# A change to a kernel

A Trainium2 kernel in Tile. Each change is traced through the code before it is run; then its result is given, and at the end why.

## The inputs

From the reference program:

~~~python
D_MODEL = 1024
BATCH = 1
SEQ = 1024
DEPTH = 1
GRID_W = 64
CTX_LEN = 256
N_HEADS = 8
HEAD_DIM = 64
ATTN_W = N_HEADS * HEAD_DIM
WIN_ROWS_MAX = 8
WIN_COLS = 16
FOURIER_GROUPS = 4
FOURIER_GROUP_DIM = 64
FOURIER_W = FOURIER_GROUPS * FOURIER_GROUP_DIM
CONV_W = 256
CONV_K = 31
N_BRANCHES = 3
NORM_EPS = 1e-6
IN_SIZES = (ATTN_W,) * 4 + (FOURIER_W,) * 2 + (CONV_W,) * 3 + (D_MODEL,) * N_BRANCHES
IN_W = sum(IN_SIZES)
kernel_name = 'hybrid_natten_fourier_conformer_prefix_block'
_drawn_inputs = setup_inputs
def setup_inputs(seed: int = 0) -> dict:
    key = jax.random.key(seed)
    ks = jax.random.split(key, 20)
    def nrm(k, shape, s):
        return jax.random.normal(k, shape, jnp.float32) * s
    return {
        'x': nrm(ks[0], (BATCH, SEQ, D_MODEL), 1.0),
        'c': nrm(ks[1], (BATCH, D_MODEL), 1.0),
        'ctx': nrm(ks[2], (BATCH, CTX_LEN, D_MODEL), 1.0),
        'c_ctx': nrm(ks[3], (D_MODEL,), 1.0),
        'w_mod': nrm(ks[4], (DEPTH, D_MODEL, 3 * D_MODEL), 0.5 * D_MODEL ** -0.5),
        'b_mod': nrm(ks[5], (DEPTH, 3 * D_MODEL), 0.01),
        'g_pre': 1.0 + nrm(ks[6], (DEPTH, D_MODEL), 0.02),
        'g_post': 1.0 + nrm(ks[7], (DEPTH, D_MODEL), 0.02),
        'w_in': nrm(ks[8], (DEPTH, D_MODEL, IN_W), D_MODEL ** -0.5),
        'rpb': nrm(ks[9], (DEPTH, N_HEADS, 2 * WIN_ROWS_MAX - 1, 2 * WIN_COLS - 1), 0.5),
        'w_four': nrm(ks[10], (DEPTH, FOURIER_W, FOURIER_W), FOURIER_W ** -0.5),
        'conv_dw': nrm(ks[11], (DEPTH, CONV_K, CONV_W), CONV_K ** -0.5),
        'conv_db': nrm(ks[12], (DEPTH, CONV_W), 0.01),
        'conv_ln_g': 1.0 + nrm(ks[13], (DEPTH, CONV_W), 0.02),
        'conv_ln_b': nrm(ks[14], (DEPTH, CONV_W), 0.01),
        'w_pw': nrm(ks[15], (DEPTH, CONV_W, CONV_W), CONV_W ** -0.5),
        'p_attn': nrm(ks[16], (DEPTH, ATTN_W, D_MODEL), ATTN_W ** -0.5),
        'p_four': nrm(ks[17], (DEPTH, FOURIER_W, D_MODEL), FOURIER_W ** -0.5),
        'p_conv': nrm(ks[18], (DEPTH, CONV_W, D_MODEL), CONV_W ** -0.5),
        'w_out': nrm(ks[19], (DEPTH, D_MODEL, D_MODEL), D_MODEL ** -0.5),
    }
def setup_inputs(seed=0):
    import zlib
    import numpy as np
    out = dict(_drawn_inputs(seed))
    spreads = {}
    factors = {'b_mod': 5.172,
     'g_pre': 6.523,
     'g_post': 25.982,
     'rpb': 5.323,
     'conv_db': 50.985,
     'conv_ln_g': 39.654,
     'conv_ln_b': 64.0}
    for name, (base, spread) in spreads.items():
        noise = np.random.default_rng([zlib.crc32(name.encode()), seed]).standard_normal(out[name].shape)
        drawn = base * np.exp(spread * noise) if base else spread * noise
        out[name] = jnp.asarray(drawn.astype(out[name].dtype))
    for name, factor in factors.items():
        out[name] = (out[name] * factor).astype(out[name].dtype)
    return out
~~~

## The kernel

This version passes the check below. Parts that the changes do not touch are left out, as marked.

~~~python
import math
from contextlib import ExitStack
import numpy as np
import concourse.bass as bass
import concourse.tile as tile
from concourse import mybir
from concourse._compat import with_exitstack
from concourse.masks import make_identity
F32 = mybir.dt.float32
F32R = mybir.dt.float32r
BF16 = mybir.dt.bfloat16
AF = mybir.ActivationFunctionType
ALU = mybir.AluOpType
PSUM = bass.MemoryType.PSUM
DRAM = bass.MemoryType.DRAM
P = 128
D = 1024
T = 1024
TC = 256
KT = D // P
EPS = 1e-6
NEG = -1.0e30
GW = 64
ROWS = T // GW
# ... lines 25 to 32 left out
COL_BSH, COL_BSC, COL_GPRE, COL_C, COL_DB, COL_LG, COL_LB, COL_DW = 0, 8, 16, 24, 32, 34, 36, 38
NCOL = COL_DW + 2 * CONV_K
def dap(ap, offset, dims):
    return bass.AP(tensor=ap.tensor, offset=ap.offset + offset, ap=dims)
# ... lines 37 to 39 left out
def block_kernel(ctx: ExitStack, tc: tile.TileContext, x, ctxt, cvec, cctx, wmodt, wgate,
                 rows2, cols, w_in, rpbp, w_four, w_pw, pst, w_out, masks, bdc, bds, dcos, dsin, out):
    nc = tc.nc
    pe, act, dve, pool, sp = nc.tensor, nc.scalar, nc.vector, nc.gpsimd, nc.sync
    def after(later, earlier):
        tc.add_manual_dep(later.ins, earlier.ins.name,
                          mybir.DependencyInfo(mybir.DependencyClass.NoSync, mybir.DependencyReason.DATA),
                          reason="issue order")
    def pools(stack, **kw):
        return stack.enter_context(tc.tile_pool(reuse_waits="tile", **kw))
    dpool = ctx.enter_context(tc.tile_pool(name="dpool", bufs=1, space=DRAM))
    vd = dpool.tile([T + TC, D], F32, name="vd")
# ... lines 52 to 57 stand in the diff
    hp = pools(hstack, name="hp", bufs=1)
    colt = cst.tile([P, NCOL], F32, name="colt")
    sp.dma_start(colt, cols)
    ident = cst.tile([P, P], F32, name="ident")
    make_identity(nc, ident)
    mhalf = cst.tile([P, 1], F32, name="mhalf")
    pool.memset(mhalf, -0.5)
    ones = cst.tile([P, P], F32, name="ones")
    pool.memset(ones, 1.0)
    hb = cst.tile([P, 4], F32, name="hb")
# ... lines 68 to 73 stand in the diff
    held = []
    state = {"raw": 0, "spl": 0}
    def wreq(ap, k, n, parts=1, lo=None):
        wq.append([ap, k, n, None, None, None, parts, lo])
        return len(wq) - 1
    def emit_raw(i):
        while state["raw"] <= min(i, len(wq) - 1):
            e = wq[state["raw"]]
            t = wp.tile([P, e[1], e[2]], F32, tag="raw", bufs=2, name=f"raw{state['raw']}")
            sp.dma_start(t, e[0])
            e[3] = t
            state["raw"] += 1
    def emit_split(i):
        while state["spl"] <= min(i, len(wq) - 1):
            j = state["spl"]
            emit_raw(j)
            e = wq[j]
# ... lines 91 to 98 stand in the diff
                for op, prev in zip(ops, held):
                    after(op, prev)
            state["spl"] += 1
    def wget(i):
        emit_split(i)
        emit_raw(i + 1)
        emit_split(i + 1)
        emit_raw(i + 2)
        return wq[i][4], wq[i][5]
    def wcol(c0, parts=1):
        return wreq(w_in[:, c0:c0 + P].rearrange("(k p) c -> p k c", p=P), KT, P, parts)
    def mm3(ps, wh, wl, mh, ml, start, stop, **kw):
        pe.matmul(ps, wh, mh, start=start, stop=False, **kw)
        pe.matmul(ps, wh, ml, start=False, stop=False, **kw)
        pe.matmul(ps, wl, mh, start=False, stop=stop, **kw)
    def tokens_half(pm, wh, wl, half):
        ps = pm.tile([P, 512], F32, tag="m", name="ps")
        s = slice(half * 512, half * 512 + 512)
        for k in range(KT):
            mm3(ps, wh[:, k], wl[:, k], hh[k][:, s], hl[k][:, s], k == 0, k == KT - 1)
# ... lines 119 to 122 left out
        ps = None
# ... lines 124 to 127 left out
    def wv(ch, kk):
        return wreq(w_in[kk * 512:(kk + 1) * 512, V0 + ch * 256:V0 + ch * 256 + 256]
                    .rearrange("(k p) c -> p k c", p=P), 4, 256, 2)
    def wdft(m, ch):
        return wreq(m[:, ch * 256:(ch + 1) * 256].rearrange("(k p) c -> p k c", p=P), 4, 256, 2)
    i_s = [[0, 0, 0] for _ in range(8)]
# ... lines 134 to 149 left out
    plan = [["s0", "s1", "q1", "s2"], ["k2", "g0", "q2", "s3"], ["k3", "g1", "q3", "s4"],
            ["g2", "s5", "g3", "s6"]]
    for what in sum(plan, []) + ["s7"]:
        n = int(what[1])
        if what[0] == "k":
            i_k[n] = wcol(K0 + n * P)
        elif what[0] == "q":
            i_q[n] = wcol(Q0 + n * P)
        elif what[0] == "g":
            i_ga[n] = wcol(GA0 + n * P)
        else:
            i_s[n][2] = wcol(SC0 + n * P)
    i_f = [wcol(SF0 + d * P) for d in (4, 5)]
    pairs = []
# ... lines 164 to 173 stand in the diff
    pz = pools(stm, name="pz", bufs=2)
    pst0 = pools(st, name="pst0", bufs=2, space=PSUM)
    ps0 = pools(st, name="ps0", bufs=1, space=PSUM)
    sman = ExitStack()
    sman.enter_context(tc.manual_schedule(engines={
        mybir.EngineType.PE, mybir.EngineType.Activation, mybir.EngineType.DVE, mybir.EngineType.Pool,
        mybir.EngineType.SP}))
    H = (slice(0, 512), slice(512, 1024))
    def wide(tag, name):
        return wp.tile([P, KT, P], F32, tag=tag, name=name).rearrange("p k c -> p (k c)")
    def row_load(src, tag):
        r = wide("wlo", f"sr_{tag}")[0:1]
        sp.dma_start(r, src)
        return r, p0.tile([P, D], F32, name=f"sb_{tag}")
    def row_act(b, h, ps):
        act.activation(b[:, H[h]], ps, AF.Tanh, scale=0.5)
    def row_end(b, h, ps):
        dve.scalar_tensor_tensor(out=b[:, H[h]], in0=b[:, H[h]], scalar=1.0, in1=ps, op0=ALU.add, op1=ALU.mult)
    def row_half(r, b, h):
        ps = pst0.tile([P, 512], F32, tag="tp", name="ps")
        pe.matmul(ps, ones[0:1, :], r[:, H[h]], start=True, stop=True)
# ... lines 195 to 197 left out
    def load_mod(kt):
        wts[kt] = []
        for s in range(2):
            if kt < 5:
                t = pz.tile([P, D], F32, tag="wmod", name="wt", bufs=NB)
            else:
                t = p0.tile([P, D], F32, tag=f"x{2 * (kt - 5) + s}", name="wt")
            sp.dma_start(t, wmodt[s * D + kt * P:s * D + (kt + 1) * P, :])
            wts[kt].append(t)
    def modulation(kt, row, av, sv, which=(0, 1)):
        m = pz.tile([P, 1], F32, tag="mm", name="m")
        for s in which:
            jk = pz.tile([P, D], F32, tag="junk", name="jk", bufs=1)
            dve.tensor_tensor_reduce(out=jk, in0=wts[kt][s], in1=row, scale=0.5,
                                     scalar=colt[:, 8 * s + kt:8 * s + kt + 1],
                                     op0=ALU.mult, op1=ALU.add, accum_out=m if s else sv[:, kt:kt + 1])
        if 1 in which:
            dve.scalar_tensor_tensor(out=av[:, kt:kt + 1], in0=m, scalar=1.0,
                                     in1=colt[:, COL_GPRE + kt:COL_GPRE + kt + 1], op0=ALU.add, op1=ALU.mult)
    def norm_load(src, i, pl):
        xt = pl.tile([P, D], F32, tag=f"x{i}", name=f"x{i}")
        sp.dma_start(xt, src[i * P:(i + 1) * P, :])
        return xt
    def norm_scale(xt, pl, jp, jtag, eng=None):
        jk = jp.tile([P, D], F32, tag=jtag, name="sq", bufs=1)
        ms = pl.tile([P, 1], F32, tag="ms", name="ms", bufs=3)
        if eng is dve:
            dve.tensor_tensor_reduce(out=jk, in0=xt, in1=xt, scale=1.0 / D, scalar=EPS, op0=ALU.mult,
                                     op1=ALU.add, accum_out=ms)
        else:
            ss = pl.tile([P, 1], F32, tag="ss", name="ss", bufs=3)
            act.activation(jk, xt, AF.Square, accum_out=ss)
            dve.tensor_scalar(out=ms, in0=ss, scalar1=1.0 / D, scalar2=EPS, op0=ALU.mult, op1=ALU.add)
        rs = pl.tile([P, 1], F32, tag="rs", name="rs", bufs=3)
        pool.tensor_tensor(out=rs, in0=ms, in1=mhalf, op=ALU.pow)
        return lambda: dve.tensor_scalar(out=xt, in0=xt, scalar1=rs, scalar2=None, op0=ALU.mult)
    av = cst.tile([P, KT], F32, name="av")
    sv = cst.tile([P, KT], F32, name="sv")
    avc = cst.tile([P, KT], F32, name="avc")
    svc = cst.tile([P, KT], F32, name="svc")
    NB, XK = 11, (4, 5, 6)
    w0 = {}
    c_ps = [[ps0.tile([P, 512], F32, name=f"c{c}_{h}") for h in range(2)] for c in range(3)]
    def w0_load(k):
        w0[k] = [pz.tile([P, 384], F32, tag="w0r", name="wr", bufs=3)]
        sp.dma_start(w0[k][0], w_in[k * P:(k + 1) * P, CA0:CA0 + 384])
    def w0_split(k):
        w0[k] += [pz.tile([P, 384], F32R, tag=f"w0{x}", name=f"w0{x}", bufs=3) for x in "hl"]
        split(*w0[k])
    xT = {}
    def turn(k, h):
        tp = pst0.tile([P, 512], F32, tag="tp", name="tp")
        for i in range(4):
            pe.transpose(tp[:, i * P:(i + 1) * P], xts[h * 4 + i][:, k * P:(k + 1) * P], ident)
        if h == 0:
            if k < 6:
                xT[k] = wide(("raw", "whi", "wlo")[k // 2], f"xT{k}")
            elif k == 6:
                xT[k] = p0.tile([P, D], F32, tag="sq", name="xT6", bufs=1)
            else:
                xT[k] = pz.tile([P, D], F32, tag="wmod", name="xT7", bufs=NB)
        act.copy(xT[k][:, H[h]], tp)
    h32s = {}
    def h_mod(k, h, eng):
        t = h32s[k, h] = pz.tile([P, 512], F32, tag="h32", name="h32", bufs=3)
        src = xT[k][:, H[h]]
        if eng is act:
            act.activation(t, src, AF.Identity, scale=av[:, k:k + 1], bias=sv[:, k:k + 1])
        else:
            dve.tensor_scalar(out=t, in0=src, scalar1=av[:, k:k + 1], scalar2=sv[:, k:k + 1],
                              op0=ALU.mult, op1=ALU.add)
    def h_split(k, h, eng=None):
        split(h32s.pop((k, h)), hh[k][:, H[h]], hl[k][:, H[h]], eng)
    def h_part(k, h, eng=None, meng=act):
        h_mod(k, h, meng)
        h_split(k, h, eng)
    def c_part(k, h):
        _, wh, wl = w0[k]
        for lo in range(2):
            for c in range(3):
                cs = slice(c * P, (c + 1) * P)
                if lo:
                    pe.matmul(c_ps[c][h], wh[:, cs], hl[k][:, H[h]], start=False, stop=k == KT - 1)
                else:
                    pe.matmul(c_ps[c][h], wh[:, cs], hh[k][:, H[h]], start=k == 0, stop=False)
                    pe.matmul(c_ps[c][h], wl[:, cs], hh[k][:, H[h]], start=False, stop=False)
    crow, xrow = row_load(cvec, "c"), row_load(cctx, "x")
    xts = [norm_load(x, i, p0) for i in range(4)]
    load_mod(0)
    w0_load(0)
    xts += [norm_load(x, i, p0) for i in range(4, 8)]
# ... lines 289 to 293 left out
    def scales(i, eng=None):
        return norm_scale(xts[i], p0, p0 if eng is None else pz, "sq" if eng is None else "junk", eng)
# ... lines 296 to 298 left out
    for h in range(2):
        pe.matmul(c_ps[1 + h][1], ones[0:1, :], xrow[0][:, H[h]], start=True, stop=True)
# ... lines 301 to 395 left out
        act.activation(th, cb, AF.Tanh, scale=0.5)
# ... lines 397 to 421 left out
        for _ in range(n):
# ... lines 423 to 452 left out
    def gate_tile(wi, pmx, tmp, pre, post):
        wh, wl = wget(wi)
        for h in range(2):
# ... lines 456 to 461 left out
            def gate(th=th, ps=ps, s=s):
# ... lines 463 to 466 left out
    def col_tile(wi, use):
        wh, wl = wget(wi)
# ... lines 469 to 473 left out
    def value_part(ch, wi, tiles):
        wh, wl = wget(i_v[ch][wi])
# ... lines 476 to 493 left out
    def context_keys(p):
        wh, wl = wget(i_kc[p])
        ps = pm.tile([P, 256], F32, tag="m", name="ps")
# ... lines 497 to 502 left out
    def dft_part(ch, i, eo):
        wh, wl = wget(i_dft[ch][i])
        eo.append(pm.tile([P, 2, 256], F32, tag="m", name="eo"))
# ... lines 506 to 512 left out
        for m in range(2):
            pse, pso = eo[0][:, m], eo[1][:, m]
# ... lines 515 to 551 left out
        for _ in range(n):
# ... lines 553 to 570 left out
        act.activation(h32, tp, AF.Identity, scale=avc[:, k:k + 1], bias=svc[:, k:k + 1])
# ... lines 572 to 578 left out
    def half_load(src, shape, tag, bp, b2, rtag=None):
# ... lines 580 to 588 left out
    ef, of, alt = [], [], []
# ... lines 590 to 604 left out
    def fold_alt(c):
# ... lines 606 to 611 left out
        ah, al = bp.tile([P, 2], F32R, name=f"ah{c}"), bp.tile([P, 2], F32R, name=f"al{c}")
# ... lines 613 to 644 left out
        ps = pt_.tile([P, 2], F32, tag="t", name="ps")
# ... lines 646 to 653 left out
    for _ in main:
# ... lines 655 to 686 left out
    def k_tile(p):
        kst = a1.tile([P, 2, T], F32R, tag="kst", name="kst", bufs=2)
        wh, wl = wget(i_k[p])
# ... lines 690 to 695 left out
    def q_tile(p):
        wh, wl = wget(i_q[p])
        for h in range(2):
            qd = a1.tile([P, 2, 2, 4, P], F32R, tag="qd", name="qd", bufs=3)
            for v in tokens_half(pm, wh, wl, h):
# ... lines 701 to 703 left out
                def put(h_, a, b, v=v, qd=qd):
                    src = v[a:a + 64].rearrange("p (r j c) -> p j r c", r=8, j=4)
                    def dst(q0, hl_):
                        return qd[q0:q0 + 64, hl_, h_, :, ::-1].rearrange("p j (r c) -> p j r c", r=8)
                    act.copy(dst(a, 0), src)
                    def low():
                        pool.tensor_copy(dst(b, 0), f32(dst(a, 0)))
                        dve.tensor_tensor(out=dst(a, 1), in0=src, in1=f32(dst(a, 0)), op=ALU.subtract)
                        dve.tensor_tensor(out=dst(b, 1), in0=src, in1=f32(dst(a, 0)), op=ALU.subtract)
                    defer(1, low)
# ... lines 714 to 749 left out
        mean = pt_.tile([P, 512], F32, tag="sw", name="mean")
# ... lines 751 to 758 left out
    for h in range(2):
        adv(4)
        pv_ = psc.tile([P, 4, 2], F32, tag="sc", name="pv_")
        for t in range(4):
            ts_ = slice(t * P, (t + 1) * P)
# ... lines 764 to 789 left out
            ps = psw.tile([P, 512], F32, tag="sw", name="ps")
# ... lines 791 to 795 left out
    for _ in main:
# ... lines 797 to 803 left out
    def s_tile(d):
        wh, wl = wget(i_s[d][2])
# ... lines 806 to 813 left out
    def ga_tile(p):
        if p == 3:
            wh, wl = wget(i_ga[p])
# ... lines 817 to 830 left out
    live = {}
# ... lines 832 to 839 left out
    def scores(p, a, j, h_):
# ... lines 841 to 843 left out
        r0 = 4 * a
        if h_ == 0:
            vt = a2.tile([P, 3, 256], F32R, tag="vt", name="vt", bufs=2)
            for g in range(3):
                sp.dma_start(f32(vt[0:4 * W, g]),
                             dap(vd[0:1, 0:1], ((r0 + 4 * g) * GW + C) * D + p * 256,
                                 [[GW * D, 4], [D, W], [1, 256]]))
# ... lines 851 to 853 left out
        pw_ = psw.tile([P, n], F32, tag="sw", name="pw_")
        mov = kst[:, h_].rearrange("p (r c) -> p r c", c=GW)[:, r0:r0 + 12, C:C + W]
# ... lines 856 to 862 left out
    def exps(p, a, j, h_):
        n = 12 * WJ[j]
        pcs, pw_ = live.pop(("ps", p, a, j, h_))
# ... lines 866 to 869 left out
        dve.tensor_tensor_reduce(out=sb_, in0=pw_, in1=bias.rearrange("p r w -> p (r w)"), scale=1.0,
                                 scalar=mx[:, 0:1], op0=ALU.add, op1=ALU.max, accum_out=mx[:, 1:2])
        nm = a2.tile([P, 1], F32, tag="nm", name="nm", bufs=3)
        dve.tensor_scalar(out=nm, in0=mx[:, 1:2], scalar1=-1.0, scalar2=None, op0=ALU.mult)
        pr = a2.tile([P, n + TC], F32, tag="pr", name="pr", bufs=3)
        sums = a2.tile([P, 2], F32, tag="sums", name="sums", bufs=3)
        act.activation(pr[:, n:n + TC], pcs, AF.Exp, bias=nm, accum_out=sums[:, 1:2])
        act.activation(pr[:, 0:n], sb_, AF.Exp, bias=nm, accum_out=sums[:, 0:1])
        live["pr", p, a, j, h_] = pr, sums
    def norm(p, a, j, h_):
# ... lines 880 to 883 left out
        dve.tensor_scalar(out=pr, in0=pr, scalar1=rc, scalar2=None, op0=ALU.mult)
    def bands(j):
        return ((P, 0, 5),) if WJ[j] == 32 else ((4 * WJ[j], 0, 3), (P, 3, 5))
    def turn(p, a, j, h_):
        n, kw = 12 * WJ[j], 4 * WJ[j]
        pr, _ = live.pop(("pr", p, a, j, h_))
        tp = ppt.tile([P, 8, P], F32, tag="tp", name="tp")
        for b in range(5):
            src = pr[:, b * kw:(b + 1) * kw] if b < 3 else pr[:, n + (b - 3) * P:n + (b - 2) * P]
            pe.transpose(tp[0:(kw if b < 3 else P), b], src, ident)
# ... lines 894 to 897 left out
    def turn_lo(p, a, j, h_):
        pt, tp = live["pt", p, a, j, h_]
        for q, b0, b1 in bands(j):
            dve.tensor_tensor(out=pt[0:q, b0:b1, 1], in0=tp[0:q, b0:b1], in1=f32(pt[0:q, b0:b1, 0]),
                              op=ALU.subtract)
    def weighted(p, a, j, h_):
        vc = kv[p][2]
        kw = 4 * WJ[j]
        vt, (pt, _) = live["vt", p, a, j], live.pop(("pt", p, a, j, h_))
# ... lines 907 to 919 left out
    def join(p, a, j, h_):
        s_, t_ = live["t"]
        o = live.pop(("o", p, a, j, h_))
# ... lines 923 to 926 left out
        dst = attn[p].rearrange("p (r c) -> p r c", c=GW)[:, 8 * a:8 * a + 8, 16 * j:16 * j + 16]
        pool.tensor_tensor(out=dst, in0=t_[:, 0:P][:, ::-1].rearrange("p (r c) -> p r c", c=16),
                           in1=t_[:, P:2 * P][:, ::-1].rearrange("p (r c) -> p r c", c=16), op=ALU.add)
    cman = ExitStack()
# ... lines 931 to 939 left out
    for i in range(NU + 4):
        n = i % 16
        if n == 0:
            for _ in cur:
                pass
            if i < NU:
                cur, left = fill_pair(i // 16), 8 * len(plan[i // 16])
                if i > 0:
                    attn.append(aop.tile([P, T], F32, tag="attn", name=f"attn{i // 16}", bufs=2))
# ... lines 949 to 967 left out
        for _ in range(share):
            next(cur, None)
        at(3, weighted)
    now[0] = None
    for h in range(2):
        s = slice(h * 512, h * 512 + 512)
        pool.tensor_tensor(out=attn[3][:, s], in0=attn[3][:, s], in1=th3[h], op=ALU.mult)
    sp.dma_start(fcd[3], attn[3])
    cman.close()
    ats.close()
    fx.close()
# ... lines 979 to 989 stand in the diff
        return gp.tile([P, T], F32R, tag=f"g{i}", name=name)
    tsum = {n: [slot(4 * i + j, f"t{n}{j}") for j in range(4)] for i, n in enumerate((2, 3, 4))}
    bop = {(1, 1): [(hh[k][:, H[0]], hl[k][:, H[0]]) for k in range(4)],
           (2, 1): [(hh[4 + k][:, H[0]], hl[4 + k][:, H[0]]) for k in range(4)],
           (2, 2): [(hh[4 + k][:, H[1]], hl[4 + k][:, H[1]]) for k in range(4)],
# ... lines 995 to 1001 stand in the diff
    def h_sums(k):
        (b11, l11), (b12, l12), _, (b22, l22) = parts(k)
        for n in (1, 2, 3, 0):
            i = 4 * k + (n - 1) % 4
            ts[n, k] = mg[MG[i // 2]][:, H[i % 2]]
        t0, t1, t2, t3 = (ts[n, k] for n in range(4))
        dve.tensor_tensor(out=t0, in0=b12, in1=l12, op=ALU.add)
        pool.tensor_tensor(out=t2, in0=b22, in1=l22, op=ALU.add)
        dve.tensor_tensor(out=t1, in0=t0, in1=b11, op=ALU.subtract)
        dve.tensor_tensor(out=t1, in0=t1, in1=l11, op=ALU.subtract)
        pool.tensor_tensor(out=t3, in0=t2, in1=t0, op=ALU.subtract)
        dve.tensor_tensor(out=t2, in0=t2, in1=t1, op=ALU.subtract)
    def h_last(k):
        b21, l21 = parts(k)[2]
        t2 = ts[4, k] = ts[2, k]
        pool.tensor_tensor(out=t2, in0=b21, in1=t2, op=ALU.subtract)
        pool.tensor_tensor(out=t2, in0=t2, in1=l21, op=ALU.add)
    def h_split(n, *ks):
# ... lines 1020 to 1025 stand in the diff
        dst = [v[:, 4 * j:4 * j + 4] for v in hl_]
# ... lines 1027 to 1036 stand in the diff
        put(n, "a12", a12, c0, 1)
    def wsum(n, i):
# ... lines 1039 to 1046 stand in the diff
        put(n, "s1", ops[n, 0], c1, 0)
        put(n, "s2", ops[n, 1], c1, 1)
    def prep_c(n):
        c2 = wtile(f"c2{n}")
# ... lines 1051 to 1068 stand in the diff
            dve.tensor_copy(t, ps)
        return t
    def emit_th(row, h, src):
        th = d2.tile([P, 512], F32, tag="th", name="th", bufs=2)
# ... lines 1073 to 1078 stand in the diff
            act.activation(mg[d + i][:, s], src, AF.Tanh, scale=0.5)
        elif kind == "s":
            emit_th(thd[d + i], h, src)
        else:
            th = d2.tile([P, 512], F32, tag="th", name="th", bufs=2)
            act.activation(th, src, AF.Tanh, scale=0.5)
# ... lines 1085 to 1092 stand in the diff
    def step(n, what):
# ... lines 1094 to 1119 stand in the diff
    allman = ExitStack()
    allman.enter_context(tc.manual_schedule(engines={
        mybir.EngineType.PE, mybir.EngineType.Activation, mybir.EngineType.DVE, mybir.EngineType.Pool,
        mybir.EngineType.SP}))
    def reg(i, h):
        emit_th(thd[12 + i], h, run(tokens_half(pm, *wf[i], h)))
    state["lo"] = dve
    wf = [wget(w) for w in i_f]
    del state["lo"]
    h_sums(0)
# ... lines 1130 to 1142 left out
    prep_a(0)
# ... lines 1144 to 1146 left out
    wsum(0, 0)
    wsum(0, 1)
    reg(1, 0)
    prep_b(0)
    wsum(0, 2)
    wsum(0, 3)
    prep_c(0)
# ... lines 1154 to 1156 left out
    order = [0, 1, 2, 3, 4, 5, 6, 7, 12, 13, 15, 14, 8, 9, 10, 11]
    gh, gl = [], []
    def stack_load():
        for k in range(8):
            for t, s in zip((hh, hl), H):
                sp.dma_start(f32(t[k][:, H[0]]), fcd[k][:, s])
    def stack_in(*ks):
        for k in ks:
            gh.append(slot(order[2 * k], f"gh{k}"))
            gl.append(slot(order[2 * k + 1], f"gl{k}"))
# ... lines 1167 to 1173 stand in the diff
    prep_d(0)
    go(0, "p1")
    h_split(3, 2, 3)
    go(0, "p2", "p5")
    h_split(4, 0, 1)
    go(0, "p6")
    prep_a(1)
    h_split(4, 2, 3)
    wsum(1, 0)
    wsum(1, 1)
    for r in range(4, 8):
        sp.dma_start(mg[r], fcd[r])
    go(0, "p3")
    go(1, "p1")
    prep_b(1)
    wsum(1, 2)
    wsum(1, 3)
    go(0, "p7", "g7")
    go(1, "p2")
    prep_c(1)
    go(0, "p4")
    prep_d(1)
    for n in range(1, NP):
        more = n + 1 < NP
        if n > 1:
            go(n, "p1", "p2")
        if not more:
            stack_load()
        go(n, "p6")
        if more:
            prep_a(n + 1)
            wsum(n + 1, 0)
            wsum(n + 1, 1)
        else:
            stack_in(0, 1)
            state["lo"] = dve
            emit_split(i_p[0])
        go(n, "p5")
        go(n, "p7")
        if more:
            go(n, "g7")
            prep_b(n + 1)
            wsum(n + 1, 2)
            wsum(n + 1, 3)
        else:
            stack_in(2, 3)
            go(n, "g7")
        go(n, "p3")
        if more:
            prep_c(n + 1)
        else:
            stack_in(4)
        go(n, "p4")
# ... lines 1227 to 1235 stand in the diff
            for b in (1, 2):
                th[b, h] = tmp("th") if b == 1 else d2.tile([P, 512], F32, tag="sw", name="th", bufs=4)
                sp.dma_start(th[b, h], thd[d + 8 * (b == 1)][:, H[h]])
        for h in range(2):
            s = H[h]
            th[0, h] = mg[d][:, s]
            for b, (k0, k1) in enumerate(((0, 4), (4, 6), (6, 8))):
                ps = bank("ps")
                for k in range(k0, k1):
                    mm3(ps, wh[:, k], wl[:, k], gh[k][:, s], gl[k][:, s], k == k0, k == k1 - 1)
# ... lines 1246 to 1336 stand in the diff
    m = np.full((P, 6, 384), NEG, np.float32)
    for a in range(2):
        for jt, (j, W, C) in enumerate(((0, 24, 0), (1, 32, 8), (3, 24, 40))):
            v = m[:, a * 3 + jt, :12 * W].reshape(8, 16, 12, W)
            for r in range(8):
                rs = min(max(8 * a + r - 4, 0), ROWS - 8) - 4 * a
                for c in range(16):
                    cs = min(max(16 * j + c - 8, 0), GW - 16) - C
                    v[7 - r, 15 - c, rs:rs + 8, cs:cs + 16] = 0.0
    return m
def _constants():
# ... lines 1348 to 1352 left out
    for i in range(2):
        s = slice(64 * i, 64 * i + 64)
        bc[s, s], bs[s, s] = np.cos(pd) / 256.0, np.sin(pd) / 256.0
    return [a.astype(np.float32) for a in (bc, bs, np.cos(ph), np.sin(ph))]
def kernel(**inputs):
# ... lines 1358 to 1360 left out
    def col(v, n):
        return v.reshape(n, P).T
# ... lines 1363 to 1367 left out
    arrays = {
        "x": g["x"][0], "ctx": g["ctx"][0], "c": g["c"], "c_ctx": g["c_ctx"][None],
        "wmodt": wm[:, :2 * D].T, "wgate": wm[:, 2 * D:],
        "rows2": np.stack([bm[2 * D:], g["g_post"][0]])[None],
        "cols": np.concatenate([col(bm[:D], 8), col(bm[D:2 * D], 8), col(g["g_pre"][0], 8), col(g["c"][0], 8),
                                col(g["conv_db"][0], 2), col(g["conv_ln_g"][0], 2), col(g["conv_ln_b"][0], 2),
                                dw[:, :P].T, dw[:, P:].T], axis=1),
        "w_in": g["w_in"][0], "rpbp": rpbp, "w_four": g["w_four"][0], "w_pw": g["w_pw"][0],
        "pst": np.concatenate([g["p_attn"][0], g["p_four"][0], g["p_conv"][0]]),
        "w_out": g["w_out"][0], "masks": _masks(), "bdc": bc, "bds": bs, "dcos": dc, "dsin": dsn,
# ... lines 1378 to 1380 left out
    for name, a in arrays.items():
        a = np.ascontiguousarray(a)
        feed[f"in_{name}_dram"] = a
        aps.append(nc.dram_tensor(f"in_{name}_dram", a.shape, mybir.dt.from_np(a.dtype), kind="ExternalInput").ap())
    o = nc.dram_tensor("out_0_dram", (T, D), F32, kind="ExternalOutput").ap()
# ... lines 1386 to 1388 left out
    return r.results[0]["out_0_dram"].reshape(1, T, D)
~~~

## The check

Each version is built for the chip and then run in the instruction-level simulator with its race detector on. The run must end, and the outputs must be finite and agree with the reference within bounds. A version can fail by a data race, a semaphore race, a deadlock, NaN or inf, wrong values, a read of memory that it has not written, or a refusal by the build. The simulator fills memory that was never written with NaN and refuses most reads of bytes that still belong to an earlier tile. Tile gives a tile its slot at its first write; tiles of one tag take their slots in the order in which the code first writes them, while other ready work may be reordered; a deadlock over slots is found when the kernel is built. The race detector takes semaphore waits and drains, with what follows from them, as order. Queue order serves between TensorE's matmuls and transposes, except in the row-tile case below; on another engine it does not order a compute instruction's write after an earlier compute instruction's read, whatever the distance. It also counts as data races, when nothing orders them, two engines on one PSUM bank and 32-partition quadrant, reads included; two matmuls from different row tiles of one tiling mode into one bank and quadrant; and two Pool instructions in which different Q7 cores both read or both write the same 16 partitions, the cores being counted from each operand's start partition. A wait on an engine's compute instruction covers its earlier compute instructions. Most reads of SBUF or PSUM bytes last written under another tensor's name are refused, padding included.

## Change 1, to the kernel above

~~~diff
--- before.py
+++ after.py
@@ -52,6 +52,7 @@
     fcd = dpool.tile([8, P, T], F32, name="fcd")
     thd = dpool.tile([16, P, T], F32, name="thd")
     rsd = dpool.tile([1, T], F32, name="rsd")
+    wsd = dpool.tile([8, P, 1024], F32, name="wsd")
     cst = ctx.enter_context(tc.tile_pool(name="cst", bufs=1))
     wp = ctx.enter_context(tc.tile_pool(name="wp", bufs=2))
     hstack = ctx.enter_context(ExitStack())
@@ -68,6 +69,7 @@
     dve.tensor_scalar(out=hb, in0=colt[:, COL_LG:COL_LG + 4], scalar1=0.5, scalar2=None, op0=ALU.mult)
     hh = [hp.tile([P, T], F32R, tag=f"hh{k}", name=f"hh{k}") for k in range(KT)]
     hl = [hp.tile([P, T], F32R, tag=f"hl{k}", name=f"hl{k}") for k in range(KT)]
+    WB = (0, 2, 4, 5, 6, 3, 7)
     def split(src, hi, lo, lo_eng=None):
         return act.copy(hi, src), (lo_eng or pool).tensor_tensor(out=lo, in0=src, in1=f32(hi), op=ALU.subtract)
     wq = []
@@ -91,8 +93,11 @@
             if e[6] == 0:
                 state["spl"] += 1
                 continue
-            e[4] = wp.tile([P, e[1], e[2]], F32R, tag="whi", name=f"whi{j}")
-            e[5] = wp.tile([P, e[1], e[2]], F32R, tag="wlo", name=f"wlo{j}")
+            if len(e) > 8:
+                e[4], e[5] = e[8]()
+            else:
+                e[4] = wp.tile([P, e[1], e[2]], F32R, tag="whi", name=f"whi{j}")
+                e[5] = wp.tile([P, e[1], e[2]], F32R, tag="wlo", name=f"wlo{j}")
             for i in range(e[6]):
                 ks = slice(i * e[1] // e[6], (i + 1) * e[1] // e[6])
                 ops = split(e[3][:, ks], e[4][:, ks], e[5][:, ks], e[7] or state.get("lo"))
@@ -164,10 +169,20 @@
     for kind, d, c0 in ([("s", 14, SF0 + 6 * P), ("g", 6, GC0), ("g", 4, GF0)]
                         + [("a", d, SA0 + d * P) for d in range(0, 8, 2)]):
         pairs.append((kind, d, [wcol(c0 + i * P, 0) for i in range(2)]))
+    i_w = []
+    def wblock(i):
+        b, j = WB[i // 2], i % 2
+        ap = (w_out[(b // 2) * 512 + j * 256:(b // 2) * 512 + j * 256 + 256, (b % 2) * 512:(b % 2) * 512 + 512]
+              .rearrange("(k p) c -> p k c", p=P) if b < 4 else
+              wsd[2 * (b - 4) + j].rearrange("p (k c) -> p k c", k=2))
+        i_w.append(wreq(ap, 2, 512))
+        wq[-1].append(lambda: wdst(i))
     for d in range(8):
         i_p[d] = wreq(pst[:, d * P:(d + 1) * P].rearrange("(k p) c -> p k c", p=P), KT, P)
-    i_o1 = [wreq(w_out[kk * 256:(kk + 1) * 256, 0:512].rearrange("(k p) c -> p k c", p=P), 2, 512)
-            for kk in range(4)]
+        for _ in range(2 if d in (4, 5, 6) else 0):
+            wblock(len(i_w))
+    for i in range(6, 14):
+        wblock(i)
     st = ExitStack()
     stm = ExitStack()
     p0 = pools(stm, name="p0", bufs=1)
@@ -979,11 +994,13 @@
     ao_stack.close()
     ms_ = ExitStack()
     mp = pools(ms_, name="mp", bufs=1, side="right")
-    mg = [mp.tile([P, T], F32, name=f"mg{d}") for d in range(8)]
+    mgt = [mp.tile([P, 4, T], F32, name=f"mg{i}") for i in range(2)]
+    mg = [mgt[d // 4][:, d % 4] for d in range(8)]
     ds = ExitStack()
     gp = pools(ds, name="gp", bufs=1)
-    d2 = pools(ds, name="d2", bufs=5)
     pm = pools(ds, name="pmd", bufs=8, space=PSUM)
+    d2s = ExitStack()
+    d2 = pools(d2s, name="d2", bufs=5)
     def tmp(name):
         return d2.tile([P, 512], F32, tag="tmp", name=name)
     def slot(i, name):
@@ -995,7 +1012,7 @@
            1: [(hh[k][:, H[1]], hl[k][:, H[1]]) for k in range(4)]}
     for n in (2, 3, 4):
         bop[n] = [(tsum[n][k // 2][:, H[k % 2]], tsum[n][2 + k // 2][:, H[k % 2]]) for k in range(4)]
-    MG = (6, 5, 4, 3, 2, 7, 1, 0)
+    MG = (6, 5, 4, 7, 3, 2, 1, 0)
     ts = {}
     def parts(k):
         return [[f32(v) for v in bop[i][k]] for i in ((1, 1), 1, (2, 1), (2, 2))]
@@ -1020,6 +1037,7 @@
         for k in ks:
             split(ts[n, k], *bop[n][k], pool if n == 4 else dve)
     ops = {}
+    NP = len(pairs)
     def wtile(nm):
         return [wp.tile([P, KT, P], F32R, tag=t, name=nm) for t in ("whi", "wlo")]
     def put(n, name, src, hl_, j):
@@ -1027,10 +1045,15 @@
         split(src, *dst, dve)
         ops[n, name] = dst
     def blocks(n):
+        if n >= NP:
+            c0, c1 = ((n - NP + 4 * i) * P for i in range(2))
+            return (mgt[0][:, :, c0:c0 + P], mgt[1][:, :, c0:c0 + P],
+                    mgt[0][:, :, c1:c1 + P], mgt[1][:, :, c1:c1 + P])
         r0, r1 = (wq[i][3] for i in pairs[n][2])
         return r0[:, 0:4], r0[:, 4:8], r1[:, 0:4], r1[:, 4:8]
     def prep_a(n):
-        emit_raw(pairs[n][2][1])
+        if n < NP:
+            emit_raw(pairs[n][2][1])
         a11, a12, _, _ = blocks(n)
         c0 = wtile(f"c0{n}")
         put(n, "a11", a11, c0, 0)
@@ -1039,8 +1062,9 @@
         a11, a12, a21, a22 = blocks(n)
         i0, i1, op = ((a21, a22, ALU.add), (ops.get((n, 0)), a11, ALU.subtract), (a11, a21, ALU.subtract),
                       (a12, ops.get((n, 1)), ALU.subtract))[i]
-        t = d2.tile([P, 512], F32, tag="sw", name=f"w{i}", bufs=4).rearrange("p (k c) -> p k c", k=4)
-        (pool if n else dve).tensor_tensor(out=t, in0=i0, in1=i1, op=op)
+        t = (d2 if n < NP else d3).tile([P, 512], F32, tag="sw", name=f"w{i}", bufs=4 if n < NP else 3)
+        t = t.rearrange("p (k c) -> p k c", k=4)
+        (pool if n % NP else dve).tensor_tensor(out=t, in0=i0, in1=i1, op=op)
         ops[n, i] = t
     def prep_b(n):
         c1 = [slot(12 + i, f"c1{n}").rearrange("p (k c) -> p k c", k=8) for i in range(2)]
@@ -1051,18 +1075,20 @@
         put(n, "s3", ops[n, 2], c2, 0)
         put(n, "s4", ops[n, 3], c2, 1)
     def prep_d(n):
-        c3 = slot(14, f"c3{n}").rearrange("p (k c) -> p k c", k=8)
+        c3 = (slot(14, f"c3{n}") if n < NP else hp.tile([P, T], F32R, tag="hh7", name=f"c3{n}"))
+        c3 = c3.rearrange("p (k c) -> p k c", k=8)
         c3 = c3[:, 0:4], c3[:, 4:8]
         put(n, "a22", blocks(n)[3], c3, 0)
-        emit_raw(pairs[n][2][1] + 2)
+        if n < NP:
+            emit_raw(pairs[n][2][1] + 2)
     def product(ps, n, a, b, start):
         ah, al = ops[n, a]
         for k in range(4):
-            mm3(ps, ah[:, k], al[:, k], *bop[b][k], start and k == 0, k == 3, skip_group_check=True)
+            mm3(ps, ah[:, k], al[:, k], *(bop if n < NP else wop)[b][k], start and k == 0, k == 3, skip_group_check=True)
     def bank(name):
         return pm.tile([P, 512], F32, tag="m", name=name)
-    def snap(ps, eng, name):
-        t = tmp(name)
+    def snap(n, ps, eng, name):
+        t = tmp(name) if n < NP else d3.tile([P, 512], F32, tag="tmp", name=name, bufs=3)
         if eng is act:
             act.copy(t, ps)
         else:
@@ -1073,6 +1099,9 @@
         act.activation(th, src, AF.Tanh, scale=0.5)
         sp.dma_start(row[:, H[h]], th)
     def emit_gate(n, i, h, src):
+        if n >= NP:
+            emit_out(n, i, h, src)
+            return
         kind, d, _ = pairs[n]
         s = H[h]
         if kind == "a":
@@ -1085,8 +1114,8 @@
             dve.scalar_tensor_tensor(out=th, in0=th, scalar=1.0, in1=src, op0=ALU.add, op1=ALU.mult)
             pool.tensor_tensor(out=mg[d + i][:, s], in0=mg[d + i][:, s], in1=th, op=ALU.mult)
             sp.dma_start(fcd[d + i][:, s], mg[d + i][:, s])
-    def add(eng, a, b, name):
-        t = tmp(name)
+    def add(n, eng, a, b, name):
+        t = tmp(name) if n < NP else d3.tile([P, 512], F32, tag="c", name=name, bufs=4)
         eng.tensor_tensor(out=t, in0=a, in1=b, op=ALU.add)
         return t
     px = {}
@@ -1094,26 +1123,26 @@
         if what == "p1":
             px[n, "x"] = bank("x")
             product(px[n, "x"], n, "a11", (1, 1), True)
-            px[n, "s1"] = snap(px[n, "x"], act, "s1")
+            px[n, "s1"] = snap(n, px[n, "x"], act, "s1")
         elif what == "p2":
             y = bank("y")
             product(y, n, "a12", (2, 1), True)
-            emit_gate(n, 0, 0, add(dve, px[n, "s1"], y, "c11"))
+            emit_gate(n, 0, 0, add(n, dve, px[n, "s1"], y, "c11"))
         elif what == "p5":
             px[n, "z"] = bank("z")
             product(px[n, "z"], n, "s1", 1, True)
-            px[n, "s5"] = snap(px[n, "z"], act, "s5")
+            px[n, "s5"] = snap(n, px[n, "z"], act, "s5")
         elif what == "p6":
             product(px[n, "x"], n, "s2", 2, False)
-            px[n, "s2"] = snap(px[n, "x"], dve, "u2")
+            px[n, "s2"] = snap(n, px[n, "x"], dve, "u2")
         elif what == "p7":
             product(px[n, "x"], n, "s3", 3, False)
-            px[n, "u3"] = snap(px[n, "x"], dve, "u3")
+            px[n, "u3"] = snap(n, px[n, "x"], dve, "u3")
         elif what == "g7":
-            emit_gate(n, 1, 1, add(pool, px[n, "u3"], px[n, "s5"], "c22"))
+            emit_gate(n, 1, 1, add(n, pool, px[n, "u3"], px[n, "s5"], "c22"))
         elif what == "p3":
             product(px[n, "z"], n, "s4", (2, 2), False)
-            emit_gate(n, 0, 1, add(dve, px[n, "s2"], px[n, "z"], "c12"))
+            emit_gate(n, 0, 1, add(n, dve, px[n, "s2"], px[n, "z"], "c12"))
         elif what == "p4":
             product(px[n, "x"], n, "a22", 4, False)
             emit_gate(n, 1, 0, px[n, "x"])
@@ -1167,7 +1196,6 @@
         for t, s in zip((hh, hl), H):
             for k in ks:
                 split(f32(t[k][:, H[0]]), gh[k][:, s], gl[k][:, s], dve)
-    NP = len(pairs)
     def go(n, *what):
         for w in what:
             step(n, w)
@@ -1227,9 +1255,63 @@
         if more:
             prep_d(n + 1)
     stack_in(5, 6, 7)
-    mh = [hp.tile([P, T], F32R, tag=f"hh{k}", name=f"mh{k}") for k in range(KT)]
-    ml = [hp.tile([P, T], F32R, tag=f"hl{k}", name=f"ml{k}") for k in range(KT)]
-    def project(d):
+    hslot = [f"h{c}{k}" for k in range(KT) for c in "hl"]
+    def hw(i, name):
+        return hp.tile([P, T], F32, tag=hslot[i], name=name)
+    wr = {}
+    def load_blocks():
+        for b in range(4):
+            for j in range(2):
+                wr[b, j] = hw(2 * b + j, f"wr{b}{j}")
+                r0 = (b // 2) * 512 + j * 256
+                sp.dma_start(wr[b, j].rearrange("p (k c) -> p k c", k=2),
+                             w_out[r0:r0 + 256, (b % 2) * 512:(b % 2) * 512 + 512].rearrange("(k p) c -> p k c", p=P))
+    def wt(n, j, eng):
+        i0, i1 = ((1, 0), (3, 4), (3, 1), (2, 5))[n]
+        wr[4 + n, j] = hw(8 + 2 * n + j if n < 2 else (2 + j if n == 2 else 12 + j), f"wt{n}{j}") \
+            if n != 2 else wr[1, j]
+        eng.tensor_tensor(out=wr[4 + n, j], in0=wr[i0, j], in1=wr[i1, j], op=ALU.subtract)
+    def wstore(n):
+        for j in range(2):
+            sp.dma_start(wsd[2 * n + j], wr[4 + n, j])
+    def wdst(i):
+        tags = (hslot[2 * i:2 * i + 2] if i < 7 else None)
+        if tags:
+            v = [hp.tile([P, T], F32R, tag=t, name=f"wo{i}") for t in tags]
+        else:
+            v = [slot((0, 1, 2, 3, 4, 5, 6, 7, 8, 9, 10, 11, 14, 15)[2 * (i - 7) + c], f"wo{i}") for c in range(2)]
+        v = [t.rearrange("p (k c) -> p k c", k=2) for t in v]
+        wop.setdefault(WK[i // 2], []).extend((v[0][:, k], v[1][:, k]) for k in range(2))
+        return v
+    wop = {}
+    WK = ((1, 1), (2, 1), 1, 2, 3, (2, 2), 4)
+    csil = cst.tile([P, KT], F32, name="csil")
+    cth = cst.tile([P, KT], F32, name="cth")
+    gacc = hw(14, "gacc")
+    gate = {}
+    def gate_rows(k):
+        if k == 0:
+            act.activation(cth, colt[:, COL_C:COL_C + KT], AF.Tanh, scale=0.5)
+            dve.scalar_tensor_tensor(out=csil, in0=cth, scalar=1.0, in1=colt[:, COL_C:COL_C + KT],
+                                     op0=ALU.add, op1=ALU.mult)
+        gw = hw(15, "gw")
+        sp.dma_start(gw, wgate[k * P:(k + 1) * P, :])
+        if k == 0:
+            dve.tensor_scalar(out=gacc, in0=gw, scalar1=csil[:, 0:1], scalar2=None, op0=ALU.mult)
+        else:
+            dve.scalar_tensor_tensor(out=gacc, in0=gw, scalar=csil[:, k:k + 1], in1=gacc, op0=ALU.mult, op1=ALU.add)
+    def gate_end():
+        grow = [hw(i, "grow") for i in (12, 13)]
+        for i, t in enumerate(grow):
+            sp.dma_start(t, dap(rows2, i * D, [[0, P], [1, D]]))
+        ggb = gate["ggb"] = hw(15, "ggb")
+        for s in H:
+            ps = bank("ps")
+            pe.matmul(ps, ones, gacc[:, s], start=True, stop=True)
+            dve.scalar_tensor_tensor(out=ggb[:, s], in0=ps, scalar=0.5, in1=grow[0][:, s], op0=ALU.mult, op1=ALU.add)
+            dve.tensor_tensor(out=ggb[:, s], in0=ggb[:, s], in1=grow[1][:, s], op=ALU.mult)
+    load_blocks()
+    def project(d, extra):
         wh, wl = wget(i_p[d])
         th = {}
         for h in range(2):
@@ -1246,91 +1328,130 @@
                 t = th[b, h]
                 dve.scalar_tensor_tensor(out=t, in0=t, scalar=1.0, in1=ps, op0=ALU.add, op1=ALU.mult)
                 if b > 0:
-                    pool.tensor_tensor(out=mg[d][:, s], in0=mg[d][:, s], in1=t, op=ALU.add)
-            done.append((d, s))
-            if len(done) > 1:
-                split_merged()
-    def split_merged():
-        d, s = done.pop(0)
-        split(mg[d][:, s], mh[d][:, s], ml[d][:, s], dve)
-    done = []
+                    (dve if d == 7 and h == 1 else pool).tensor_tensor(out=mg[d][:, s], in0=mg[d][:, s], in1=t, op=ALU.add)
+            extra(h)
+    def side(d, h):
+        if d < 4:
+            gate_rows(2 * d + h)
+        if d == 1:
+            wt(0, h, dve)
+        elif d == 2:
+            wt(1, h, dve)
+            wt(2, h, pool)
+            if h:
+                wstore(0)
+        elif d == 3:
+            wt(3, h, dve)
+            if h:
+                wstore(1)
+                wstore(2)
+        elif d == 4 and h == 0:
+            wstore(3)
+            gate_end()
+        if d in (4, 5, 6) and h:
+            emit_split(i_w[2 * (d - 4) + 1])
+        if d == 7 and h == 0:
+            emit_split(i_w[6])
+            c0 = wtile("c0o")
+            put(NP, "a11", mgt[0][:, :, 0:P], c0, 0)
+            ops["c0"] = c0
     for d in range(8):
-        project(d)
-    split_merged()
+        project(d, lambda h: side(d, h))
+    d2s.close()
+    d3 = pools(ds, name="d3", bufs=4)
+    ssum = cst.tile([P, 16], F32, name="ssum")
+    yrow = {}
+    xts = {}
+    def x_load(n):
+        for i in range(2):
+            t = xts[n, i] = wp.tile([P, D], F32, tag="raw", name="xt", bufs=2)
+            r = (n - NP + 4 * i) * P
+            sp.dma_start(t, x[r:r + P, :])
+    def emit_out(n, i, h, src):
+        t = n - NP + 4 * i
+        ggb = gate["ggb"]
+        sq = d3.tile([P, 512], mybir.dt.bfloat16, tag="sq", name="sq", bufs=1)
+        act.activation(sq, src, AF.Square, accum_out=ssum[:, 2 * t + h:2 * t + h + 1])
+        if (i, h) == (1, 0):
+            y = d3.tile([P, 512], F32, tag="c", name="y")
+            dve.tensor_tensor(out=y, in0=src, in1=ggb[:, H[h]], op=ALU.mult)
+        else:
+            y = src
+            pool.tensor_tensor(out=y, in0=y, in1=ggb[:, H[h]], op=ALU.mult)
+        yrow[t, h] = y
+        if (t, 1 - h) not in yrow:
+            return
+        v = d3.tile([P, 1], F32, tag="v", name="v", bufs=2)
+        dve.tensor_tensor(out=v, in0=ssum[:, 2 * t:2 * t + 1], in1=ssum[:, 2 * t + 1:2 * t + 2], op=ALU.add)
+        dve.tensor_scalar(out=v, in0=v, scalar1=1.0 / D, scalar2=16.0 * EPS, op0=ALU.mult, op1=ALU.add)
+        rs = d3.tile([P, 1], F32, tag="rs", name="rs", bufs=2)
+        pool.tensor_tensor(out=rs, in0=v, in1=mhalf, op=ALU.pow)
+        xt = xts[n, i]
+        for hh_ in (1 - h, h):
+            s = H[hh_]
+            dve.scalar_tensor_tensor(out=xt[:, s], in0=yrow[t, hh_], scalar=rs, in1=xt[:, s], op0=ALU.mult, op1=ALU.add)
+            sp.dma_start(out[t * P:(t + 1) * P, s], xt[:, s])
+    n = NP
+    a12 = mgt[1][:, :, 0:P]
+    dst = [v[:, 4:8] for v in ops["c0"]]
+    for ks in (slice(0, 3), slice(3, 4)):
+        split(a12[:, ks], *(v[:, ks] for v in dst), dve)
+    ops[n, "a12"] = dst
+    wsum(n, 0)
+    wsum(n, 1)
+    go(n, "p1")
+    prep_b(n)
+    emit_split(i_w[7])
+    go(n, "p2")
+    wsum(n, 2)
+    wsum(n, 3)
+    emit_split(i_w[8])
+    go(n, "p5")
+    prep_c(n)
+    emit_split(i_w[9])
+    emit_split(i_w[10])
+    go(n, "p6")
+    emit_split(i_w[11])
+    prep_d(n)
+    go(n, "p7")
+    emit_split(i_w[12])
+    emit_split(i_w[13])
+    x_load(n)
+    go(n, "g7")
+    prep_a(n + 1)
+    wsum(n + 1, 0)
+    wsum(n + 1, 1)
+    go(n, "p3")
+    prep_b(n + 1)
+    wsum(n + 1, 2)
+    wsum(n + 1, 3)
+    prep_c(n + 1)
+    go(n, "p4")
+    prep_d(n + 1)
+    for n in range(NP + 1, NP + 4):
+        more = n + 1 < NP + 4
+        x_load(n)
+        go(n, "p1", "p2")
+        go(n, "p6")
+        if more:
+            prep_a(n + 1)
+            wsum(n + 1, 0)
+            wsum(n + 1, 1)
+        go(n, "p5")
+        go(n, "p7")
+        go(n, "g7")
+        if more:
+            prep_b(n + 1)
+            wsum(n + 1, 2)
+            wsum(n + 1, 3)
+        go(n, "p3")
+        if more:
+            prep_c(n + 1)
+        go(n, "p4")
+        if more:
+            prep_d(n + 1)
     allman.close()
     ds.close()
-    fs = ExitStack()
-    op = pools(fs, name="op", bufs=1)
-    o2 = pools(fs, name="o2", bufs=2)
-    pso = pools(fs, name="pso", bufs=1, space=PSUM)
-    p1 = [pso.tile([P, 512], F32, name=f"po{t}") for t in range(8)]
-    woh = op.tile([P, KT, 512], F32R, name="woh")
-    wol = op.tile([P, KT, 512], F32R, name="wol")
-    for k in range(KT):
-        wh, wl = wget(i_o1[k // 2])
-        for t in range(8):
-            ts_ = slice(t * P, (t + 1) * P)
-            mm3(p1[t], mh[k][:, ts_], ml[k][:, ts_], wh[:, k % 2], wl[:, k % 2], k == 0, k == KT - 1)
-        r = o2.tile([P, 512], F32, tag="wor", name="r")
-        sp.dma_start(r, w_out[k * P:(k + 1) * P, 512:1024])
-        split(r, woh[:, k], wol[:, k], dve)
-    csil = cst.tile([P, KT], F32, name="csil")
-    cth = cst.tile([P, KT], F32, name="cth")
-    act.activation(cth, colt[:, COL_C:COL_C + KT], AF.Tanh, scale=0.5)
-    dve.scalar_tensor_tensor(out=csil, in0=cth, scalar=1.0, in1=colt[:, COL_C:COL_C + KT], op0=ALU.add, op1=ALU.mult)
-    gacc = op.tile([P, D], F32, name="gacc")
-    for k in range(KT):
-        gw = o2.tile([P, D], F32, tag="xo", name="gw")
-        sp.dma_start(gw, wgate[k * P:(k + 1) * P, :])
-        if k == 0:
-            dve.tensor_scalar(out=gacc, in0=gw, scalar1=csil[:, 0:1], scalar2=None, op0=ALU.mult)
-        else:
-            dve.scalar_tensor_tensor(out=gacc, in0=gw, scalar=csil[:, k:k + 1], in1=gacc, op0=ALU.mult, op1=ALU.add)
-    grow = []
-    for i in range(2):
-        t = o2.tile([P, D], F32, tag="xo", name="grow")
-        sp.dma_start(t, dap(rows2, i * D, [[0, P], [1, D]]))
-        grow.append(t)
-    ggb = op.tile([P, D], F32, name="ggb")
-    ys, s1 = [], []
-    for t in range(8):
-        y = op.tile([P, 512], F32, name=f"y{t}")
-        dve.tensor_copy(y, p1[t])
-        sq = o2.tile([P, 512], F32, tag="osq", name="sq")
-        ss = o2.tile([P, 2], F32, name=f"ss{t}", bufs=1)
-        act.activation(sq, y, AF.Square, accum_out=ss[:, 0:1])
-        ys.append(y)
-        s1.append(ss)
-    for h in range(2):
-        s = slice(h * 512, h * 512 + 512)
-        ps = pso.tile([P, 512], F32, name=f"po{6 + h}")
-        pe.matmul(ps, ones, gacc[:, s], start=True, stop=True)
-        dve.scalar_tensor_tensor(out=ggb[:, s], in0=ps, scalar=0.5, in1=grow[0][:, s], op0=ALU.mult, op1=ALU.add)
-        pool.tensor_tensor(out=ggb[:, s], in0=ggb[:, s], in1=grow[1][:, s], op=ALU.mult)
-    for t in range(8):
-        pool.tensor_tensor(out=ys[t], in0=ys[t], in1=ggb[:, 0:512], op=ALU.mult)
-    for t in range(8):
-        ts_ = slice(t * P, (t + 1) * P)
-        xt = o2.tile([P, D], F32, tag="xo", name="xt")
-        sp.dma_start(xt, x[ts_, :])
-        ps = pso.tile([P, 512], F32, name=f"po{t}")
-        for k in range(KT):
-            mm3(ps, mh[k][:, ts_], ml[k][:, ts_], woh[:, k], wol[:, k], k == 0, k == KT - 1)
-        sq = o2.tile([P, 512], F32, tag="osq", name="sq")
-        act.activation(sq, ps, AF.Square, accum_out=s1[t][:, 1:2])
-        v = o2.tile([P, 1], F32, tag="ov", name="v")
-        dve.tensor_tensor(out=v, in0=s1[t][:, 0:1], in1=s1[t][:, 1:2], op=ALU.add)
-        dve.tensor_scalar(out=v, in0=v, scalar1=1.0 / D, scalar2=16.0 * EPS, op0=ALU.mult, op1=ALU.add)
-        rs = o2.tile([P, 1], F32, tag="or", name="rs")
-        pool.tensor_tensor(out=rs, in0=v, in1=mhalf, op=ALU.pow)
-        yg = o2.tile([P, 512], F32, tag="yg", name="yg")
-        dve.tensor_tensor(out=yg, in0=ps, in1=ggb[:, 512:], op=ALU.mult)
-        o = o2.tile([P, D], F32, tag="oo", name="o")
-        for h, src in ((0, ys[t]), (1, yg)):
-            s = slice(h * 512, h * 512 + 512)
-            dve.scalar_tensor_tensor(out=o[:, s], in0=src, scalar=rs, in1=xt[:, s], op0=ALU.mult, op1=ALU.add)
-            sp.dma_start(out[ts_, s], o[:, s])
-    fs.close()
     ms_.close()
     hstack.close()
 def _masks():
~~~

### Trace

1. The diff, in order.
- DRAM tile `wsd` [8,P,1024] is added. `WB` lists seven blocks.
- `emit_split` takes destinations from `e[8]()` when the entry has nine fields.
- The queue: `wblock` entries follow `i_p[4]`, `i_p[5]`, `i_p[6]` (two each), and eight follow `i_p[7]`.
- `mg` becomes slices of two [P,4,T] tiles. `d2` gets its own stack above `pm`. `MG` is reordered.
- `blocks`, `prep_a`, `wsum`, `prep_d`, `product`, `snap`, `add` and `emit_gate` get an `n >= NP` branch.
- New: `hw`, `load_blocks`, `wt`, `wstore`, `wdst`, `gate_rows`, `gate_end`, `side`. Merged splits and the `op`/`o2`/`pso` epilogue are removed.
- New: pool `d3`, `ssum`, `x_load`, `emit_out`, and four Winograd steps n = 7..10.

2. Queue indices. With B = `i_p[4]`: w0,w1 = B+1,B+2; p5 = B+3; w2,w3; p6 = B+6; w4,w5; p7 = B+9; w6..w13 = B+10..B+17. `wblock` is a function, so each lambda binds its own `i`. `wreq` makes eight fields and the append makes nine, so `len(e) > 8` is true for these only. `wdst` and `wop` are bound before the first such split, in `wget(i_p[4])`. A wget holds at most two `raw` tiles unsplit, and `raw` has two slots.

3. Is `wsd` read before it is written? Its first reading block is w4 (b=4), whose raw load is emitted by `wget(i_p[6])`. `wstore(0)` is at d=2 h=1, `wstore(1)` and `wstore(2)` at d=3 h=1, and `wstore(3)` at d=4 h=0. w6, w8 and w12 load later still. Tile records the DRAM tile's write and read, so the load waits for the store's completion. The Trainium skill's DMA page says that two DMAs on one queue are not ordered by it, so that wait matters; both accesses name one tile, `wsd`, which supplies it.

4. The `hp` slots, each with one buffer.
- `load_blocks` takes 0..7 (`hh0` to `hl3`) after `stack_in(5, 6, 7)`, the last reader of the old contents.
- `wt(0)` writes 8,9 at d=1. `wt(1)` writes 10,11 and `wt(2)` overwrites `wr[1,j]` (2,3) at d=2, after `wt(0)` read it. `wt(3)` writes 12,13 at d=3.
- `gacc` is 14, `gw` 15. `grow` takes 12,13 after `wstore(3)`. `ggb` takes 15 after the eighth `gw`.
- w0 takes 0,1 at d=4; `wr[0]` was last read at d=1. w1 takes 2,3 at the end of d=4; stored at d=3. w2 takes 4,5, read by `wt(3)`. w3 takes 6,7. w4 takes 8,9 and w5 10,11, both stored. w6 takes 12,13 at `wget(i_p[7])`, after `gate_end`.
- `c3` takes `hh7` after `gacc`'s last matmul.
Every first write follows the previous tenant's last access in code order, so no slot cycle forms.

5. The algebra. Blocks 0..3 are B11, B12, B21, B22. `wt`: wr4 = B12−B11, wr5 = B22−wr4, wr6 = B22−B12, wr7 = B21−wr5. `h_sums` and `h_last` form the same four. `WB` (0,2,4,5,6,3,7) against `WK` ((1,1),(2,1),1,2,3,(2,2),4) pairs each correctly. Each key gets four [P,512] pairs, two from j=0 and two from j=1, in row order. `blocks(7)` gives tokens 0..127 and 512..639 over features 0..511 (`mgt[0]`) and 512..1023 (`mgt[1]`). Output row tile `t = n - NP + 4 * i` gives 0 and 4, then 3 and 7 at n=10, and h picks the column half.

6. Are the operands ready? p1 uses w0,w1; p2 uses w2,w3; p5 uses w4,w5. p6 uses w6 and w7, w7 being split before p2. w8 and w9 are split before p7, w10 and w11 before p3, w12 and w13 before p4. `a11` reads `mgt[0]` at d=7 h=0, when mg[0..3] are final; `a12` reads `mgt[1]` after project(7).

7. The `g` slots. w7..w13 take 0..11, 14, 15, and `c1` takes 12,13. That is sixteen distinct slots, all first rewritten after the last `gh`/`gl` matmul. `c1` for n+1 is written after p5 and p6 of n.

8. `whi`/`wlo`, two slots: p6, p7, `c0o` (replaces p6), `c2` (replaces p7), then c0 for n=8 (replaces `c0o` after p1 and p2). In the loop c0 comes after p2 and c2 after p3. Both close.

9. `d3` rings. `sw` has 3 buffers for four sums: w3 replaces w0, read in `prep_b`. The next w0 replaces w1, read by `wsum(n, 3)`; the next w1 replaces w2, read in `prep_c`. `tmp` has 3: s1, s5, u2, then u3 replaces s1, read at p2. At n=8 s1, u2 and s5 take the slots of s5 and u3 (read at g7) and of u2 (read at p3), and u3 replaces s1. `c` has 4: c11, c22, c12, y; the next c11 comes after p4. `xt` uses `raw`: the second `x_load` follows p4 of n=7, whose `emit_out` is the last reader.

10. Could `emit_out` mix values? Square reads `src` first and the in-place Pool multiply on the same tile follows under a tracked dependency. For (1,0) `src` is PSUM: ACT and DVE both read one bank. The Trainium skill's PSUM page counts read against read as a collision; Tile serialises two engines on one bank. Pool gets only SBUF tiles, since c11, c12 and c22 come from `add`. `sq` is bf16, in SBUF, while `accum_out` is an F32 column of `ssum`, each written before its pair is read. The scale 16·EPS and `ggb` are as in the removed code.

11. `MG` is still a permutation of 0..7, so sixteen half rows stay distinct for i = 0..15. The loads of `mg[4..7]` come after `h_split(4, 2, 3)`. Lines 1130-1142 are left out, but no value is aliased by the table itself.

12. Space in bytes. While `d2` is open: hp 65536, gp 65536, mp 32768, wp 24576, d2 10240+8192+4096 = 22528; sum 210944. Printed `cst` with padding: 416+512+32+512+32+128+64, plus `ssum` 64, gives 1760. The total is 212704 against about 212,800. `d3` is 6144+6144+8192+1024+128 = 21632, below `d2`. Growth over the passing version is 64 bytes; unseen `cst` tiles cannot be added up, so a small risk stays.

13. Pools: `d2` is the last SBUF pool on its side when `d2s` closes, and `d3` opens in its place after all `th` reads. `xts = {}` rebinds a name whose older readers have already run.

14. Forecast. No trip showed a stale slot, a missing writer or a wrong block. The riskiest new access is the reload of `wsd`, closed by `wstore(n)` preceding each load on a tracked tile. Remaining doubt lies with the margin of about 100 bytes and the pool switch inside the manual schedule. A pass is the expected result.

Verdict before the run: it passes the check (chance of passing: 77 in 100).

### Result

The version passed the check.

## Why change 1 passed

A near version deadlocked:

~~~text
DeadlockException: Deadlock detected!
Tile c37_8971 (needed by I-8972, InstTensorCopy from kernel.py::74) is waiting for a slot of tag 'hl7' of pool 'hp' (bufs=1); all of that tag's slots are held by ggb_8537.
Tile xt_9000 (needed by I-9001, InstDMACopy from kernel.py::1369) is waiting for a slot of tag 'raw' of pool 'wp' (bufs=2); all of that tag's slots are held by raw75_8988, raw76_8994.
If the tiles on a line above must be live at the same time, raise bufs= for their tag or give some of them another tag.
  line 1507, in kernel: with tile.TileContext(nc) as tc:
~~~

From that version to this one:

~~~diff
--- before.py
+++ after.py
@@ -1013,5 +1013,5 @@
     for n in (2, 3, 4):
         bop[n] = [(tsum[n][k // 2][:, H[k % 2]], tsum[n][2 + k // 2][:, H[k % 2]]) for k in range(4)]
-    MG = (6, 5, 4, 3, 2, 7, 1, 0)
+    MG = (6, 5, 4, 7, 3, 2, 1, 0)
     ts = {}
     def parts(k):
@@ -1076,5 +1076,5 @@
         put(n, "s4", ops[n, 3], c2, 1)
     def prep_d(n):
-        c3 = (slot(14, f"c3{n}") if n < NP else hp.tile([P, T], F32R, tag="hl7", name=f"c3{n}"))
+        c3 = (slot(14, f"c3{n}") if n < NP else hp.tile([P, T], F32R, tag="hh7", name=f"c3{n}"))
         c3 = c3.rearrange("p (k c) -> p k c", k=8)
         c3 = c3[:, 0:4], c3[:, 4:8]
~~~

The place where the near version broke is the `c3` tile of `prep_d(n)` for n >= NP, which borrows a single-buffer slot of `hp`. `hslot` puts `gacc` (14) on `hh7` and `ggb` (15) on `hl7`. `gacc` is last read by `pe.matmul(ps, ones, gacc[:, s], start=True, stop=True)` in `gate_end`, at d=4, before `prep_d(NP)`. `ggb` is read by every `emit_out`, up to n=10. The line `hp.tile([P, T], F32R, tag="hh7", name=f"c3{n}")` therefore takes a slot whose tenant has finished.

The near version asked for `hl7`. Its message says so: tile `c37_8971`, needed by a tensor copy (likely the `act.copy` in `split` that `put(n, "a22", ...)` makes), waits for the slot held by `ggb_8537`. `ggb` is released only after later `emit_out` calls, which stand behind that copy under `manual_schedule`. The second line, `xt_9000` waiting on `raw75_8988` and `raw76_8994`, is likely a follower: the splits that free those raw tiles come after `prep_d(n)`.

The rule, from the statement of the check and the message: a tile takes its tag's slot at its first write, and with bufs=1 it waits for the tenant's last access. The two versions also differ in `MG`. It is a permutation in both, and nothing in the message ties it to the cycle.

On a chip. No chip run of this version is shown, and a pass in the simulator leaves that open.

The trace in hindsight. The forecast was right. Step 4 decided it with "`c3` takes `hh7` after `gacc`'s last matmul", together with `ggb` on 15. The queue offsets, the block pairing, the 14 + 2 slots, the rings and the 212704-byte total recount alike. Step 14 ranked the `wsd` reload as riskiest, though the near version broke on the `hp` tenancy. The run settles the doubts of steps 12 and 13: the build found space and the `d2`/`d3` switch held. Steps 11 and 12 touched left-out lines and said so or bounded them.

To carry over. When a change lends one-buffer slots to tiles of a later phase under a manual schedule, list each slot's tenant with its last reader in issue order; a tenant read until the end, such as an output scale, must not share its tag with a tile first written before that end if the tenant's remaining reads stand behind that write.
